# A change to a kernel

A Trainium2 kernel in Tile for eight cores. Each change is traced through the code before it is run; then its result is given, and at the end why.

## The inputs

From the reference program:

~~~python
D_MODEL = 1024
BATCH = 1
SEQ = 512
DEPTH = 2
N_META = 16
MLA_HEADS = 8
MLA_Q_RANK = 256
MLA_KV_RANK = 128
MLA_NOPE = 64
MLA_ROPE = 32
MLA_V = 64
ROPE_THETA = 10000.0
ATT_BLOCK = 128
DN_HEADS = 4
DN_DK = 128
DN_DV = 128
DN_CONV = 4
DN_CHUNK = 64
CV_CH = 512
CV_WIDTH = 31
D_FF = 2816
N_EXPERTS = 8
TOP_K = 2
D_FF_EXPERT = 1408
ALPHA = (2 * DEPTH) ** 0.25
BETA = (8 * DEPTH) ** -0.25
EPS = 1e-6
NEG_INF = -1e30
MLA_QK = MLA_NOPE + MLA_ROPE
DN_QKV = 2 * DN_HEADS * DN_DK + DN_HEADS * DN_DV
IN_SIZES = (MLA_Q_RANK, MLA_KV_RANK, MLA_ROPE, DN_QKV, DN_HEADS * DN_DV, DN_HEADS, DN_HEADS, CV_CH, CV_CH, D_MODEL, D_MODEL, D_MODEL)
IN_COLS = sum(IN_SIZES)
kernel_name = 'hybrid_gated_mla_deltanet_conformer_moe'
~~~

The reference program's inputs, by name, type and shape, before any split over the cores:

~~~text
x: bfloat16 [1, 512, 1024]
meta_tokens: bfloat16 [16, 1024]
w_in: bfloat16 [2, 1024, 6568]
mla_q_norm: bfloat16 [2, 256]
mla_w_uq: bfloat16 [2, 256, 768]
mla_kv_norm: bfloat16 [2, 128]
mla_w_ukv: bfloat16 [2, 128, 1024]
dn_conv_w: bfloat16 [2, 4, 1536]
dn_a_log: bfloat16 [2, 4]
dn_dt_bias: bfloat16 [2, 4]
dn_o_norm: bfloat16 [2, 128]
cv_dw_w: bfloat16 [2, 31, 512]
cv_dw_b: bfloat16 [2, 512]
cv_ln_g: bfloat16 [2, 512]
cv_ln_b: bfloat16 [2, 512]
w_br_mla: bfloat16 [2, 512, 1024]
w_br_dn: bfloat16 [2, 512, 1024]
w_br_cv: bfloat16 [2, 512, 1024]
w_mix_out: bfloat16 [2, 1024, 1024]
ln1_g: bfloat16 [2, 1024]
ln1_b: bfloat16 [2, 1024]
ln2_g: bfloat16 [2, 1024]
ln2_b: bfloat16 [2, 1024]
ffn_w_gate: bfloat16 [1, 1024, 2816]
ffn_w_up: bfloat16 [1, 1024, 2816]
ffn_w_down: bfloat16 [1, 2816, 1024]
moe_w_router: bfloat16 [1, 1024, 8]
moe_w_gate: bfloat16 [1, 8, 1024, 1408]
moe_w_up: bfloat16 [1, 8, 1024, 1408]
moe_w_down: bfloat16 [1, 8, 1408, 1024]
~~~

## The kernel

This version passes the check below. Parts that the changes do not touch are left out, as marked.

~~~python
import numpy as np
import ml_dtypes
import concourse.bass as bass
from concourse import mybir
BF = mybir.dt.bfloat16
HF = mybir.dt.float16
F32 = mybir.dt.float32
I32 = mybir.dt.int32
AF = mybir.ActivationFunctionType
OP = mybir.AluOpType
AX = mybir.AxisListType
G8 = [list(range(8))]
ALPHA = 4.0 ** 0.25
EPS = 1e-6
CORES = ("core_a", "core_b", "hbm")
O_Z, O_B, O_A, O_CA, O_CB, O_G = 1952, 2464, 2468, 2472, 2984, 3496
DBG = None
def input_shard_spec():
    return {
        "x": (None, CORES, None),
        "mla_w_uq": (None, None, CORES),
        "mla_w_ukv": (None, None, CORES),
        "ffn_w_gate": (None, None, CORES),
        "ffn_w_up": (None, None, CORES),
        "moe_w_gate": (None, CORES, None, None),
        "moe_w_up": (None, CORES, None, None),
        "moe_w_down": (None, CORES, None, None),
    }
def _consts():
    i = np.arange(128)
    ident = np.eye(128)
# ... lines 32 to 38 left out
    id2 = np.concatenate([np.tile(np.eye(64), (2, 1)), np.zeros((128, 64))], 1)
# ... lines 40 to 49 left out
    cs = np.zeros((8, 80, 32))
# ... lines 51 to 64 left out
        cs=cs.reshape(8 * 80, 32).astype(np.float32), eye=eye.astype(np.float32),
        io=np.broadcast_to(np.arange(1, 529), (128, 528)).astype(np.float16),
        valid=valid.reshape(256, 5).astype(np.float32),
    )
def kernel(tc, ins, outs):
    nc = tc.nc
    out = outs[0]
    V, S, P, T, Y = nc.vector, nc.scalar, nc.gpsimd, nc.tensor, nc.sync
    C = {k: nc.inline_tensor(v, name="c_" + k) for k, v in _consts().items()}
# ... lines 74 to 79 left out
    def drain(g):
        for _ in g:
            pass
    def zip_(*gs):
        gs = list(gs)
        while gs:
            for g in list(gs):
                try:
                    next(g)
                except StopIteration:
                    gs.remove(g)
            yield
    def merge(main, fill):
        for _ in main:
            next(fill, None)
            yield
    def delay(g, n):
        for _ in range(n):
            yield
        yield from g
    es = contextlib.ExitStack()
    with es:
        es.enter_context(tc.manual_schedule())
        cp = es.enter_context(tc.sbuf_pool(name="const", bufs=1))
        wp = es.enter_context(tc.sbuf_pool(name="wts", bufs=1))
        ap = es.enter_context(tc.sbuf_pool(name="act", bufs=1))
        pb = es.enter_context(tc.psum_pool(name="pb", bufs=2))
        ps = es.enter_context(tc.psum_pool(name="ps", bufs=1))
        pd = es.enter_context(tc.psum_pool(name="pd", bufs=3))
        def dn(dt=F32):
            return pd.tile([128, 512 if dt == F32 else 1024], dt, name="dn", tag="dn")
        def big():
            return pb.tile([128, 1024], F32, name="big", tag="big")
        def sm(dt=F32):
            return ps.tile([128, 512 if dt == F32 else 1024], dt, name="sm", tag="sm")
        def mm(o, l, r, st=True, sp=True):
            T.matmul(o, lhsT=l, rhs=r, start=st, stop=sp)
        def tap(name, a):
            if DBG == name:
                p, f = a.shape[0], a.free_size()
                P.dma_start(out=out[0, 0:p, 0:f], in_=a)
        x0 = ap.tile([80, 1024], BF, name="x0", tag="gR")
        Y.dma_start(out=x0[16:80, :], in_=ins["x"][0])
        Y.dma_start(out=x0[0:16, :], in_=ins["meta_tokens"][:, :])
        cm_ = cp.tile([128, 3, 128], BF, name="cm")
        S.dma_start(out=cm_[:], in_=C["cm"][:, :].rearrange("p (a b) -> p a b", a=3))
        identb, mneg, onesb = [cm_[:, i] for i in range(3)]
        cb = cp.tile([128, 8, 128], HF, name="cb")
        ident, ones, id2, sl, upi, b8, b32, b128 = [cb[:, i] for i in range(8)]
        cf = cp.tile([128, 4, 128], F32, name="cf")
        ut, msgn, onesf, idf = [cf[:, i] for i in range(4)]
        mt = cp.tile([128, 528], F32, name="mt")
        cst = cp.tile([80, 32], F32, name="cst")
        hot = cp.tile([128, 8], F32, name="hot")
        valid = cp.tile([128, 5], F32, name="valid")
        def load_consts():
            Y.dma_start(out=cb[:], in_=C["cb"][:, :].rearrange("p (a b) -> p a b", a=8))
            Y.dma_start(out=cst[:], in_=C["cs"][bass.ds(pid * 80, 80), :])
        def load_consts2():
            Y.dma_start(out=valid[:], in_=C["valid"][bass.ds(pid % 2 * 128, 128), :])
            Y.dma_start(out=cf[:], in_=C["cf"][:, :].rearrange("p (a b) -> p a b", a=4))
        def load_consts3():
            Y.dma_start(out=mt[:], in_=C["mt"][:, :])
            Y.dma_start(out=hot[:], in_=C["eye"][bass.ds(pid, 1), :].rearrange("o (p f) -> (o p) f", f=8))
        flight = []
        def wload(o, i):
            d = Y.dma_start(out=o, in_=i)
            if len(flight) >= 3:
                tc.add_manual_dep(d.ins, flight[-3].ins.name, mybir.DependencyInfo(mybir.DependencyClass.Sync, mybir.DependencyReason.DATA), reason="bounded prefetch")
            flight.append(d)
        def bc(a, n, ax):
            a = a.unsqueeze(ax)
            sh = list(a.shape)
            sh[ax] = n
            return a.to_broadcast(sh)
        def load_params():
            pr = ap.tile([128, 2, 128], BF, name="pr", tag="d_zg")
            prc = ap.tile([4, 2, 3, 128], BF, name="prc", tag="tb")
# ... lines 158 to 170 left out
            alog = cp.tile([128, 4], BF, name="alog")
# ... lines 172 to 174 left out
        ci = {nm: ap.tile([128, 292], HF, name="ci" + nm) for nm in "kqv"}
        hc = ap.tile([128, 560], HF, name="hc")
        hx = ap.tile([128, 8, 544], HF, name="hx")
        cgx = ap.tile([128, 4, 528], HF, name="cgx")
        cn = ap.tile([80, 512], HF, name="cn")
# ... lines 180 to 185 left out
        hres = ap.tile([128, 8, 80], F32, name="hres", tag="hres")
        hown = ap.tile([128, 8, 80], HF, name="hown", tag="hown")
# ... lines 188 to 194 left out
        def res0():
            for h in range(2):
                V.tensor_copy(hres[:, 4 * h:4 * h + 4, :], x0v[h])
        def gather(o, i):
            with tc.collective(replica_groups=G8, shared_outs=[o], sems=1) as cc:
                (r,) = cc.sems
                n = cc.remote_dma_broadcast_einops(o, i, remote_sem=r, repeat="R p f -> S p R f")
                cc.wait_inc(r, n, acquire=[o])
        def gather_tok(own, gx, pad=0):
            n0 = own.shape[2] - 64
            xv = gx[:, :, pad + 16:pad + 528].rearrange("p k (r x) -> p k r x", r=8)
            with tc.collective(replica_groups=G8, shared_outs=[xv], sems=1) as cc:
                n = cc.remote_dma_broadcast_einops(xv, own[:, :, n0:n0 + 64], remote_sem=cc.sems[0], repeat="R p k x -> S p k R x")
                cc.wait_inc(cc.sems[0], n, acquire=[xv])
            if n0:
                V.tensor_copy(gx[:, :, pad:pad + 16], own[:, :, 0:16])
            return gx
        def load_params2():
            pr = cp.tile([128, 2, 128], BF, name="pr2")
            P.memset(pr[:], 0.0)
            for i, n in enumerate(["cv_ln_g", "cv_ln_b"]):
                for l in range(2):
                    Y.dma_start(out=pr[4 * i:4 * i + 4, l, :].rearrange("q (r p) -> q r p", r=8),
                                in_=ins[n][l].rearrange("(r q p) -> q r p", r=8, q=4))
            for i, n in enumerate(["ln1_g", "ln1_b", "ln2_g", "ln2_b"]):
                Y.dma_start(out=pr[8 + 8 * i:16 + 8 * i, :, :], in_=ins[n][:, :].rearrange("l (a b) -> a l b", a=8))
            return pr
        def prep_params(l, pr, prc, alog):
# ... lines 223 to 226 left out
            prt = cp.tile([128, 34], F32, name=f"prt{l}")
            V.tensor_copy(prt[:, 0:12], pt[:, 128:140])
            V.tensor_copy(prt[:, 12:34], pt[:, 12:34])
            negA = cp.tile([128, 2], F32, name=f"negA{l}")
# ... lines 231 to 234 left out
        def prep_taps(prt, negA):
            dg = {}
            wst = cp.tile([128, 16, 64], HF, name="wst")
            for nm, pc in (("k", 4), ("q", 0), ("v", 8)):
                dg[nm] = cp.tile([128, 4, 128], HF, name="dg" + nm)
            def fill():
                for eng, nm, pc in ((V, "k", 4), (P, "q", 0), (P, "v", 8)):
                    for j in range(4):
                        eng.tensor_scalar(dg[nm][:, j, :], ident, prt[:, pc + j:pc + j + 1], None, op0=OP.mult)
                    if nm != "q":
                        yield
                for m in range(16):
                    P.tensor_scalar(wst[:, m, :], id2[:, 0:64], prt[:, 12 + m:13 + m], 0.5, op0=OP.mult, op1=OP.mult)
            return prt, negA, dg, wst, fill()
        def load_mixer_weights(l):
            w = ins["w_in"][l]
            W = {}
            kp = "(k p) n -> p k n"
            W["a"] = wp.tile([128, 8, 416], BF, name="wa")
            W["ba"] = wp.tile([128, 8, 2], BF, name="wba")
            def la():
                if l == 0:
                    Y.dma_start(out=W["a"][:], in_=w[:, 0:416].rearrange(kp, p=128))
                    return
                for k in range(0, 8, 2):
                    wload(W["a"][:, k:k + 2], w[k * 128:(k + 2) * 128, 0:416].rearrange(kp, p=128))
            def lc(nm, off):
                W[nm] = wp.tile([128, 8, 128], BF, name="w" + nm)
                wload(W[nm][:], w[:, bass.ds(pid // 2 * 128 + off, 128)].rearrange(kp, p=128))
# ... lines 264 to 272 left out
            W["uq"] = wp.tile([128, 2, 128], BF, name="wuq")
# ... lines 274 to 277 left out
            W["ukv"] = wp.tile([128, 128], BF, name="wukv")
# ... lines 279 to 281 left out
            W["cv"] = wp.tile([128, 8, 128], BF, name="wcv")
            wload(W["cv"][:, :, 0:64], w[:, bass.ds(pid * 64 + O_CA, 64)].rearrange(kp, p=128))
            wload(W["cv"][:, :, 64:128], w[:, bass.ds(pid * 64 + O_CB, 64)].rearrange(kp, p=128))
            W["g"] = wp.tile([128, 8, 3, 128], BF, name="wg")
# ... lines 286 to 289 left out
        def load_tail_weights(l):
            W = {}
            for n in ["cv", "mla", "dn"]:
                W[n] = wp.tile([128, 4, 1024], BF, name="wbr_" + n, tag="wbr_" + n)
                src = ins["w_br_" + n][l].rearrange("(q p) n -> q p n" if n == "dn" else "(r q p) n -> q r p n", q=4, **({} if n == "dn" else {"r": 8}))
                for q in range(4):
                    wload(W[n][:, q, :], src[q])
            W["mix"] = wp.tile([128, 8, 1024], BF, name="wmix", tag="wmix")
            src = ins["w_mix_out"][l].rearrange("(k p) n -> p k n", p=128)
            for k in range(8):
                wload(W["mix"][:, k, :], src[:, k, :])
            return W
        def rsq(src, n, nm, scale, eps=EPS):
            p = src.shape[0]
            x, y, w, r = [ap.tile([p, n], F32, name=t + nm) for t in ("rx", "ry", "rw", "rr")]
            x, y, w, r = x[:], y[:], w[:], r[:]
            V.tensor_scalar(x, src, 256.0 * scale, 256.0 * eps, op0=OP.mult, op1=OP.add)
            V.tensor_scalar(y.bitcast(I32), x.bitcast(I32), -0.5, float(0x5F3759DF), op0=OP.mult, op1=OP.add)
            V.tensor_tensor(w, x, y, op=OP.mult)
            V.tensor_tensor(r, w, y, op=OP.mult)
            V.scalar_tensor_tensor(y, r, -3.0, y, op0=OP.add, op1=OP.mult)
            V.scalar_tensor_tensor(w, r, -3.0, w, op0=OP.add, op1=OP.mult)
            V.tensor_tensor(r, w, y, op=OP.mult)
            V.scalar_tensor_tensor(y, r, -12.0, y, op0=OP.add, op1=OP.mult)
            return y
        def send(rx, src, pat, **kw):
            with tc.collective(replica_groups=G8, shared_outs=[rx[:]], sems=1) as cc:
                i_ = cc.remote_dma_broadcast_einops(rx[:], src, remote_sem=cc.sems[0], rearrange=pat, **kw)
                cc.wait_inc(cc.sems[0], i_, acquire=[rx[:]])
        TOK = "R (q p) S x -> S (R p) q x"
        def c_path(hown, W, PR):
# ... lines 321 to 323 left out
            ca = ap.tile([80, 416], F32, name="ca", tag="tg", bufs=2)
            V.tensor_copy(ca[:], c[0:80, 0:416])
            ss = ap.tile([80, 2], F32, name="ss")
            jk = ap.tile([80, 256], F32, name="jk", tag="tg", bufs=2)
            V.scalar_tensor_tensor(jk[:], ca[:, 0:256], 1.0 / 256, ca[:, 0:256], op0=OP.mult, op1=OP.mult, accum_out=ss[:, 0:1])
            V.scalar_tensor_tensor(jk[:, 0:128], ca[:, 256:384], 1.0 / 128, ca[:, 256:384], op0=OP.mult, op1=OP.mult, accum_out=ss[:, 1:2])
            t1 = ap.tile([80, 4, 16], F32, name="ropet")
# ... lines 331 to 346 left out
            cgo = ap.tile([128, 4, 80], HF, name="cgo")
# ... lines 348 to 352 left out
        def mixer(l, cpath, hx, W, WT, PR):
# ... lines 354 to 356 left out
            for n in ("mla", "cv"):
                rx[n] = ap.tile([128, 4, nt], HF, name="rx_" + n)
            rx["dn"] = ap.tile([128, 8, nt], HF, name="rx_dn")
            rx["g"] = ap.tile([128, 8, 3, nt], HF, name="rx_g")
            st = {"l": l}
            n3 = 288
            def to_rm(fn, t, src):
                fn(t[:, :, x0_:x0_ + 64], src[:, 0:512].rearrange("p (r x) -> p r x", r=8))
                if l == 0:
                    fn(t[:, :, 0:16], bc(src[:, 512:528], 8, 1))
            def proj(p, w, meta=True):
                for k in range(8):
                    mm(p[:, 0:512], w(k), hx[:, k, 32:544], k == 0, k == 7)
                    if k in (2, 5):
                        yield
                if meta:
                    for k in range(8):
                        mm(p[:, 512:528], w(k), hx[:, k, 16:32], k == 0, k == 7)
                yield
            def conformer():
                p = big()
                yield from proj(p, lambda k: W["cv"][:, k, :])
                tb = ap.tile([64, 528], F32, name="tb", tag="tb")
# ... lines 380 to 394 left out
                cR = ap.tile([64, 8, nt], HF, name="cR", tag="cR")
# ... lines 396 to 399 left out
            def gates():
                gR = ap.tile([128, 3, 8, nt], HF, name="gR", tag="gR")
                pend = None
                def fin(b, p):
                    tg = ap.tile([128, 528], F32, name="tg", tag="tg", bufs=2)
                    m_ = 528 if l == 0 else 512
                    S.activation(tg[:, 0:m_], p[:, 0:m_], AF.Tanh, scale=0.5)
                    yield
                    to_rm(lambda o, i: V.tensor_scalar(o, i, 0.5, 0.5, op0=OP.mult, op1=OP.add), gR[:, b], tg)
# ... lines 409 to 413 left out
            def mla():
# ... lines 415 to 421 left out
                qT = ap.tile([128, 528], HF, name="qT", tag="qT")
                V.tensor_tensor(qT[:], p[:, 0:528], mt[:], op=OP.mult)
                kT = ap.tile([128, 528], HF, name="kT", tag="kT")
# ... lines 425 to 436 left out
                vt = ap.tile([128, 5, 64], HF, name="vt")
                S.copy(vt[:, 0:4], p[:, 0:256].rearrange("p (c x) -> p c x", c=4))
                S.copy(vt[0:16, 4], p[0:16, 256:320])
                mR = ap.tile([64, 8, nt], HF, name="mR", tag="mR")
                def chunk(i):
# ... lines 442 to 452 left out
                    st_ = ap.tile([128, 3], F32, name="st", bufs=2)
                    V.reduce_max(st_[0:nq, 0:1], p[0:nq, 496:512 + n], axis=AX.X, negate=True)
                    yield
                    pr = ap.tile([128, 528], HF, name="pr_", tag="pr_", bufs=2)
# ... lines 457 to 467 left out
                    pts = ap.tile([128, 640], HF, name="pts", tag="pts", bufs=2)
# ... lines 469 to 488 left out
            def c3(t, n=96):
                return t[:, 0:3 * n].rearrange("p (c x) -> p c x", c=3)
            def dt(nm, n=96, p=96):
                return ap.tile([p, 3, n], HF, name="d_" + nm, tag="d_" + {"UT": "P2", "TT": "P2T", "G": "sv", "QT": "P4T", "N32": "sv", "MT": "kbe", "w": "vb", "N96": "sq"}.get(nm, nm))
            def dproj(w):
                p = dn()
                for k in range(8):
                    mm(p[:, 0:n3], w[:, k, :], hx[:, k, bass.ds(hoff, n3)], k == 0, k == 7)
                return p
            def silu(p, nm):
                t = ap.tile([128, n3], F32, name="d_th", tag="d_th", bufs=2)
                S.activation(t[:], p[:, 0:n3], AF.Tanh, scale=0.5)
                s = ap.tile([128, n3], HF, name="d_s" + nm, tag="d_s" + nm)
                V.scalar_tensor_tensor(s[:], t[:], 1.0, p[:, 0:n3], op0=OP.add, op1=OP.mult)
                return s
            def split(r, n):
                h_, l_ = ap.tile([96, n], HF, name=f"d_rh{n}"), ap.tile([96, n], HF, name=f"d_rl{n}")
                V.tensor_copy(h_[:], r)
                V.tensor_tensor(l_[:], r, h_[:], op=OP.subtract)
                return h_, l_
            def spread(p, h_, l_, o):
                for cc in range(3):
                    for t, s_ in ((h_, True), (l_, False)):
                        mm(p[:, cc * 96:(cc + 1) * 96], t[:, o + cc:o + cc + 1].to_broadcast([96, 128]), ident[0:96, 0:96], s_, not s_)
            m0, m1 = valid[:, 3:4], valid[:, 4:5]
            def zgate():
                p = dproj(W["z"])
                yield
                sz = silu(p, "z")
                zg = ap.tile([128, 3, n3], HF, name="d_zg", tag="d_zg")
                for i, m_ in ((0, m0), (1, m1)):
                    V.tensor_scalar(zg[:, i, :], sz[:], prt[:, 32:33], m_, op0=OP.mult, op1=OP.mult)
                st["zg"] = zg
                yield
            def dn_front():
# ... lines 524 to 527 left out
                bas = ap.tile([96, 3, 2], F32, name="d_bas")
# ... lines 529 to 531 left out
                d1 = ap.tile([96, 8, 3], F32, name="d_1")
# ... lines 533 to 547 left out
                def conv(nm):
                    p = dn()
                    for j in range(4):
                        mm(p[:, 0:n3], dgs[nm][:, j, :], ci[nm][:, 1 + j:1 + j + n3], j == 0, j == 3)
                    return p
                sk = silu(conv("k"), "k")
                sqk = ap.tile([128, n3], BF, name="d_qk", tag="d_N")
# ... lines 555 to 559 left out
                sqq = ap.tile([128, n3], BF, name="d_qq", tag="d_qq")
# ... lines 561 to 568 left out
                R = dn()
# ... lines 570 to 572 left out
                ssn = ap.tile([96, 6], F32, name="d_ssn")
# ... lines 574 to 579 left out
                cd = ap.tile([128, 3], F32, name="d_cd")
                V.tensor_tensor(kds, pg[0:96, 8:11], gc, op=OP.subtract)
                S.activation(cd[:], pg[:, 8:11], AF.Exp)
                EG = ap.tile([128, n3], HF, name="d_EG")
# ... lines 584 to 586 left out
                D = ap.tile([96, 3, 96], F32, name="d_D", tag="d_D")
# ... lines 588 to 594 left out
            def dn_core():
# ... lines 596 to 599 left out
                kn = ap.tile([128, n3], HF, name="d_kn")
                qn = ap.tile([128, n3], HF, name="d_qn")
# ... lines 602 to 608 left out
                def prod(pairs, m=96, n=96):
                    p = dn()
                    for cc in range(3):
                        for i, (a, b) in enumerate(pairs):
                            mm(p[0:m, cc * n:(cc + 1) * n], a if a is ident96 else a[:, cc, :], b[:, cc, :], i == 0, i == len(pairs) - 1)
                    return c3(p[0:m, :], n)
                def ev(p, nm, eng, n=96, m=96):
                    t = dt(nm, n, m)
                    S.copy(t[:], p) if eng is S else V.tensor_copy(t[:], p)
                    return t
                def msk(a, m, nm):
                    t = dt(nm)
                    V.tensor_tensor(t[:], a, bc(m[0:96, 0:96], 3, 1), op=OP.mult)
                    return t
                gml = ap.tile([96, 3, 96], F32, name="d_gml", tag="d_gml")
                for cc in range(3):
                    V.scalar_tensor_tensor(gml[:, cc, :], gm[:, cc, :], nb_[:, cc:cc + 1], sl[0:96, 0:96], op0=OP.mult, op1=OP.mult)
                N = dt("N")
# ... lines 627 to 631 left out
                E = msk(N[:], b8, "E")
                ET = msk(c3(pt[0:96, :]), b8, "ET")
                X, XT = dt("X"), dt("XT")
# ... lines 635 to 640 left out
                gmu = ap.tile([96, 3, 96], HF, name="d_gmu")
# ... lines 642 to 644 left out
                Z = ev(prod([(ident96, X), (P2T, X)]), "Z", S)
                ZT = ev(prod([(ident96, XT), (P2, XT)]), "ZT", V)
# ... lines 647 to 655 left out
                X = ev(prod([(ident96, Z), (P4T, Z)]), "X", S)
                XT = ev(prod([(ident96, ZT), (Z, P4T)]), "XT", V)
                yield
                E, ET = ev(prod([(XT, N32)]), "E", S), ev(prod([(N32, XT)]), "ET", V)
# ... lines 660 to 666 left out
                Z = ev(prod([(ident96, X), (ET, X)]), "Z", S)
                ZT = ev(prod([(ident96, XT), (X, ET)]), "ZT", V)
# ... lines 669 to 671 left out
                X = ev(prod([(ident96, Z), (E2T, Z)]), "X", S)
                XT = ev(prod([(ident96, ZT), (Z, E2T)]), "XT", V)
                yield
                E, ET = ev(prod([(XT, N96)]), "E", S), ev(prod([(N96, XT)]), "ET", V)
                yield
                qd = ap.tile([128, n3], HF, name="d_qd")
                V.tensor_tensor(qd[:], qn[:], EG[:], op=OP.mult)
                UT = ev(prod([(ident96, ET), (E, ET)]), "UT", V)
                yield
                XT = ev(prod([(ident96, XT), (X, UT)]), "TT", V)
# ... lines 682 to 688 left out
                MT = dt("MT", 128, 128)
                p = prod([(w, kd)], 128, 128)
                Sb = ap.tile([128, 128], HF, name="d_Sb", bufs=2)
# ... lines 692 to 694 left out
                QT = dt("QT", 96, 128)
# ... lines 696 to 699 left out
                for cc in (1, 2):
# ... lines 701 to 705 left out
                    Sb = ap.tile([128, 128], HF, name="d_Sb", bufs=2)
                    S.copy(Sb[:], sp_[:, 0:128])
                    yield
                Sg = ap.tile([128, 8, 128], HF, name="d_Sg", tag="tg", bufs=2)
                with tc.collective(replica_groups=G8, shared_outs=[Sg[:]], sems=1) as cc_:
                    i_ = cc_.remote_dma_broadcast_einops(Sg[:], Sb[:], remote_sem=cc_.sems[0], repeat="R p f -> S p R f")
                    cc_.wait_inc(cc_.sems[0], i_, acquire=[Sg[:]])
                pt = dn(HF)
                T.transpose(pt[:, 0:128], MT[:, 0, :], ident)
                T.transpose(pt[:, 128:256], MT[:, 1, :], ident)
                M01 = ap.tile([128, 2, 128], HF, name="d_M01")
# ... lines 717 to 722 left out
                G2 = ap.tile([128, 96], HF, name="d_G2")
# ... lines 724 to 732 left out
            def dn_out():
# ... lines 734 to 736 left out
                osq = ap.tile([128, n3], BF, name="d_osq", tag="d_qq")
                S.activation(osq[:], po[:, 0:n3], AF.Square)
                of = ap.tile([128, 2, n3], F32, name="d_of", tag="tb")
# ... lines 740 to 747 left out
                dR = ap.tile([128, 8, nt], HF, name="dR", tag="d_gml")
# ... lines 749 to 762 left out
        def ln_fm(xr, nt, gcol, bcol, prt, own_only=False):
            p = sm()
            for k in range(8):
                mm(p[:, 0:nt], onesf, xr[:, k, :], k == 0, k == 7)
            mu = ap.tile([128, 80], F32, name="lnmu")
            V.tensor_scalar(mu[:, 0:nt], p[:, 0:nt], 1.0 / 1024, None, op0=OP.mult)
            xc = ap.tile([128, 8, nt], F32, name="lnxc", tag="tb")
            V.tensor_tensor(xc[:], xr, bc(mu[:, 0:nt], 8, 1), op=OP.subtract)
            sq = ap.tile([128, 8, nt], BF, name="lnsq", tag="pts", bufs=2)
            S.activation(sq[:], xc[:], AF.Square)
            p = sm()
            for k in range(8):
                mm(p[:, 0:nt], onesb, sq[:, k, :], k == 0, k == 7)
            rs = rsq(p[:, 0:nt], nt, "ln", 1.0 / 1024)
            V.tensor_tensor(xc[:], xc[:], bc(rs, 8, 1), op=OP.mult)
            V.tensor_tensor(xc[:], xc[:], bc(prt[:, gcol:gcol + 8], nt, 2), op=OP.mult)
            ho = ap.tile([128, 8, nt], HF, name="hown", tag="hown")
            V.tensor_tensor(ho[:], xc[:], bc(prt[:, bcol:bcol + 8], nt, 2), op=OP.add)
            if own_only:
                return ho, None
            def residual():
                hr = ap.tile([128, 8, nt], F32, name="hres", tag="hres")
                V.tensor_tensor(hr[:], xc[:], bc(prt[:, bcol:bcol + 8], nt, 2), op=OP.add)
                return hr
            return ho, residual
        def m8(p, nt):
            return p[:].rearrange("p (m x) -> p m x", m=8)[:, :, 0:nt]
        def branch(rx, nt, W, b, n, src, big_):
            for m in range(8):
                for q in range(4):
                    mm(big_[:, m * 128:m * 128 + nt], W[n][:, q, m * 128:(m + 1) * 128], src[:, q, :], q == 0, q == 3)
                if m % 3 == 2:
                    yield
            yield
        def gated(rx, nt, b, p):
            t = ap.tile([128, 8, nt], F32, name=f"mg{b}", tag="tb" if b == 2 else "tg", bufs=1 if b == 2 else 2)
            V.tensor_tensor(t[:], m8(p, nt), rx["g"][:, :, b, :], op=OP.mult)
            return t
        def tail_pre(rx, nt, W, prt_, st):
# ... lines 802 to 811 left out
            mu = ap.tile([128, 80], F32, name="lnmu")
            S.mul(mu[:, 0:nt], p[:, 0:nt], 1.0 / 512)
            xc = ap.tile([128, 4, nt], F32, name="cvxc", tag="pr_", bufs=2)
            yield
            V.tensor_tensor(xc[:], cvt[:], bc(mu[:, 0:nt], 4, 1), op=OP.subtract)
            sq = ap.tile([128, 4, nt], BF, name="cvsq", tag="pts", bufs=2)
# ... lines 818 to 826 left out
            th = ap.tile([128, 4, nt], F32, name="cvth", tag="pr_", bufs=2)
            S.activation(th[:], xc[:], AF.Tanh, scale=0.5)
            V.tensor_scalar(th[:], th[:], 0.5, 0.5, op0=OP.mult, op1=OP.add)
            cvy = ap.tile([128, 4, nt], HF, name="cvy")
# ... lines 831 to 840 left out
        def tail_post(rx, nt, hres, W, st):
            dy = ap.tile([128, 4, nt], HF, name="dy")
# ... lines 843 to 847 left out
            mb = ap.tile([128, 8, nt], HF, name="mb", tag="pts", bufs=2)
# ... lines 849 to 853 left out
            xr = ap.tile([128, 8, nt], F32, name="xr", tag="gR")
# ... lines 855 to 857 left out
        W = next(g)
        load_consts()
        LP = load_params()
# ... lines 861 to 865 left out
        PRA = [prep_params(l, *LP) for l in range(2)]
# ... lines 867 to 870 left out
        WT = load_tail_weights(0)
        wgu = wp.tile([128, 2, 8, 352], BF, name="wgu", tag="wgu")
        for i, n in enumerate(["ffn_w_gate", "ffn_w_up"]):
            wload(wgu[:, i], ins[n][0].rearrange("(k p) n -> p k n", p=128))
        wdn = wp.tile([128, 22, 1024], BF, name="wdn", tag="wdn")
# ... lines 876 to 878 left out
        PRL = cp.tile([128, 2, 40], F32, name="prl")
# ... lines 880 to 882 left out
        hres = res()
        tap("h1", hres[:].rearrange("p k x -> p (k x)"))
        rh = ap.tile([128, 22, 80], HF, name="rh", tag="gR")
        for t in range(3):
# ... lines 887 to 889 left out
            for i in range(2):
                for k in range(8):
                    mm(p[0:f, i * 512:(i + 1) * 512], wgu[:, i, k, t * 128:t * 128 + f], hx[:, k, 32:544], k == 0, k == 7)
                for k in range(8):
                    mm(pm[0:f, i * 16:i * 16 + 16], wgu[:, i, k, t * 128:t * 128 + f], hx[:, k, 16:32], k == 0, k == 7)
            sg = ap.tile([128, 528], HF, name="sg", tag="cR")
            S.activation(sg[0:f, 0:512], p[0:f, 0:512], AF.Silu)
            S.activation(sg[0:f, 512:528], pm[0:f, 0:16], AF.Silu)
            hd = ap.tile([128, 8, 80], HF, name=f"hid{t}", tag=("qT", "kT", "mR")[t])
            V.tensor_tensor(hd[0:f, :, 16:80], sg[0:f, 0:512].rearrange("p (r x) -> p r x", r=8), p[0:f, 512:1024].rearrange("p (r x) -> p r x", r=8), op=OP.mult)
            V.tensor_tensor(hd[0:f, :, 0:16], bc(sg[0:f, 512:528], 8, 1), bc(pm[0:f, 16:32], 8, 1), op=OP.mult)
            d = rh[:, 8 * t:8 * t + nq, :]
            with tc.collective(replica_groups=G8, shared_outs=[d], sems=1) as cc:
                i_ = cc.remote_dma_broadcast_einops(d, hd[0:f], remote_sem=cc.sems[0], rearrange=TOK, sizes={"p": 16})
                cc.wait_inc(cc.sems[0], i_, acquire=[d])
        PR1 = prep_taps(*PRA[1])
        drain(PR1[4])
        p = big()
        for q in range(22):
            for m in range(8):
                mm(p[:, m * 128:m * 128 + 80], wdn[:, q, m * 128:(m + 1) * 128], rh[:, q, :], q == 0 and m % 4 == 0, q == 21 and m % 4 == 3)
        xr = ap.tile([128, 8, 80], F32, name="xr", tag="gR")
        V.scalar_tensor_tensor(xr[:], hres[:], ALPHA, m8(p, 80), op0=OP.mult, op1=OP.add)
        hown, res = ln_fm(xr[:], 80, 24, 32, PRL[:, 0])
        gather_tok(hown, hx, 16)
        hres = res()
        tap("h2", hres[:].rearrange("p k x -> p (k x)"))
        W = list(load_mixer_weights(1))[-1]
        WT = load_tail_weights(1)
        wr = wp.tile([128, 8, 8], BF, name="wr")
        wload(wr[:], ins["moe_w_router"][0].rearrange("(k p) e -> p k e", p=128))
        wmg = wp.tile([128, 2, 8, 1408], BF, name="wmg", tag="wdn")
        for i, n in enumerate(["moe_w_gate", "moe_w_up"]):
            src = ins[n][0, 0].rearrange("(k p) n -> p k n", p=128)
            for k in range(8):
                wload(wmg[:, i, k], src[:, k])
        rx, nt, st = mixer(1, c_path(hown, W, PR1), hx, W, WT, PR1)
        hown, res = tail_post(rx, nt, hres[:, :, 16:80], WT, st)
        pl = dn()
        for k in range(8):
            mm(pl[0:64, 0:8], hown[:, k, :], wr[:, k, :], k == 0, k == 7)
        pt = dn(HF)
        for k in range(8):
            T.transpose(pt[0:64, k * 128:(k + 1) * 128], hown[:, k, :], ident)
        r1 = ap.tile([64, 4], F32, name="rt")
        lg, l2, e1 = [ap.tile([64, 8], F32, name="lg" + n) for n in "abc"]
        gd = ap.tile([64, 8], HF, name="gd")
        V.tensor_copy(lg[:], pl[0:64, 0:8])
        xg = ap.tile([64, 1024], HF, name="xg", tag="tg", bufs=2)
        S.copy(xg[:, 0:512], pt[0:64, 0:512])
        V.tensor_copy(xg[:, 512:1024], pt[0:64, 512:1024])
        V.reduce_max(r1[:, 0:1], lg[:], axis=AX.X, negate=True)
        V.tensor_scalar(l2[:], lg[:], r1[:, 0:1], None, op0=OP.add)
        S.activation(e1[:], l2[:], AF.Exp)
# ... lines 944 to 950 left out
        V.scalar_tensor_tensor(gd[:], e1[:], r1[:, 3:4], l2[:], op0=OP.mult, op1=OP.mult)
        hxf = hx[:].rearrange("p k x -> p (k x)")
        xt = hxf[:, 0:4096].rearrange("p (q f) -> p q f", q=4)
        gx = ap.tile([128, 4, 8], HF, name="gx")
        with tc.collective(replica_groups=G8, shared_outs=[xt, gx[:]], sems=2) as cc:
            i1 = cc.remote_dma_broadcast_einops(xt, xg[:], remote_sem=cc.sems[0], repeat="R (q p) f -> S (R p) q f", sizes={"p": 16})
            i2 = cc.remote_dma_broadcast_einops(gx[:], gd[:], remote_sem=cc.sems[1], repeat="R (q p) f -> S (R p) q f", sizes={"p": 16})
            cc.wait_inc(cc.sems[0], i1, acquire=[xt])
            cc.wait_inc(cc.sems[1], i2, acquire=[gx[:]])
        hres = res()
        io = ap.tile([128, 528], HF, name="io", tag="qT")
        Y.dma_start(out=io[:], in_=C["io"][:, :])
        wmd = []
        src = ins["moe_w_down"][0, 0].rearrange("(k p) n -> p k n", p=128)
        for k, n in ((0, "mla"), (4, "dn"), (8, "cv")):
            t = wp.tile([128, 4, 1024], BF, name=f"wmd{k}", tag="wbr_" + n)
            for k2 in range(k, min(k + 4, 11)):
                wload(t[:, k2 - k], src[:, k2])
                wmd.append(t[:, k2 - k])
        gs = ap.tile([128, 4, 8], F32, name="gs")
        ge, se, cn_, ps_ = [ap.tile([128, 4], F32, name="g" + n) for n in "escp"]
        sh = ap.tile([128, 9], HF, name="gsh")
        V.tensor_tensor(gs[:], gx[:], bc(hot[:], 4, 1), op=OP.mult)
        V.reduce_sum(ge[:], gs[:], axis=AX.X)
        V.tensor_scalar(sh[:, 0:4], ge[:], 0.0, None, op0=OP.is_gt)
        V.memset(sh[:, 4:5], 0.0)
        for q in range(4):
            V.tensor_tensor(sh[:, 5 + q:6 + q], sh[:, 4 + q:5 + q], sh[:, q:q + 1], op=OP.add)
        p = dn()
        mm(p[:, 0:4], upi, sh[:, 0:4], True, False)
        mm(p[:, 0:4], ones, sh[:, 4:8], False, False)
        mm(p[:, 4:5], ones, sh[:, 8:9], False, True)
        V.tensor_tensor(ps_[:], p[:, 0:4], sh[:, 0:4], op=OP.mult)
        cnt = ap.tile([1, 1], I32, name="cnt")
        V.tensor_copy(cnt[:], p[0:1, 4:5])
        mo = wp.tile([128, 4736], HF, name="mo", tag="wgu")
        NS = 192
        hm = mo[:, 0:11 * NS].rearrange("p (t x) -> p t x", t=11)
        sel, selw = [mo[:, o:o + 4 * NS].rearrange("p (q x) -> p q x", q=4) for o in (11 * NS, 15 * NS)]
        selT = mo[:, 19 * NS:19 * NS + 1024].rearrange("p (c x) -> p c x", c=2)
        yr = wp.tile([128, 2, 8, 512], HF, name="yr", tag="wmix")
        yp, ry = yr[:, 0], yr[:, 1].rearrange("p r (m x) -> p r m x", m=8)
        yx = [wp.tile([128, 4, 512], HF, name=f"yx{i}", tag=t) for i, t in enumerate(("wa", "wg"))]
        for i in range(2):
            P.memset(yx[i][:], 0.0)
        def moe_pass(s0, n, first):
            cs = [(0, min(128, n))] + ([(128, n - 128)] if n > 128 else [])
            for q in range(4):
                V.tensor_scalar(sel[:, q, 0:n], io[:, s0:s0 + n], ps_[:, q:q + 1], None, op0=OP.is_equal)
            for q in range(4):
                P.tensor_scalar(selw[:, q, 0:n], sel[:, q, 0:n], ge[:, q:q + 1], None, op0=OP.mult)
            xs = ap.tile([128, 8, NS], HF, name="xs", tag="gR")
            for h in range(2):
                p = big()
                for k in range(4):
                    o = k // 2 * 512 + k % 2 * 256
                    for q in range(4):
                        mm(p[:, o:o + n], xt[:, q, (4 * h + k) * 128:(4 * h + k + 1) * 128], sel[:, q, 0:n], q == 0 , q == 3)
                for e in range(2):
                    (S.copy if e else V.tensor_copy)(xs[:, 4 * h + 2 * e:4 * h + 2 * e + 2, 0:n],
                                                     p[:, e * 512:(e + 1) * 512].rearrange("p (k x) -> p k x", k=2)[:, :, 0:n])
            for t in range(11):
                p = dn()
                for i in range(2):
                    for k in range(8):
                        mm(p[:, i * 256:i * 256 + n], wmg[:, i, k, t * 128:(t + 1) * 128], xs[:, k, 0:n], k == 0, k == 7)
                sg = ap.tile([128, NS], F32, name="sgm", tag="tg", bufs=2)
                S.activation(sg[:, 0:n], p[:, 0:n], AF.Silu)
                V.tensor_tensor(hm[:, t, 0:n], sg[:, 0:n], p[:, 256:256 + n], op=OP.mult)
                if t == 3:
                    for c, (c0, cn_) in enumerate(cs):
                        pt = sm(HF)
                        for q in range(4):
                            T.transpose(pt[0:cn_, q * 128:(q + 1) * 128], selw[:, q, c0:c0 + cn_], ident)
                        V.tensor_copy(selT[0:cn_, c, :].rearrange("s (r q x) -> s q r x", r=8, q=4), pt[0:cn_, 0:512].rearrange("s (q r x) -> s q r x", q=4, r=8))
            yy = [wp.tile([128, 1024], HF, name=f"yy{c}", tag=t) for c, t in enumerate(("wz", "wcv"))]
            for c, (c0, cn_) in enumerate(cs):
                p = big()
                for h in range(2):
                    for t in range(11):
                        mm(p[0:cn_, h * 512:(h + 1) * 512], hm[:, t, c0:c0 + cn_], wmd[t][:, h * 512:(h + 1) * 512], t == 0, t == 10)
                    (S.copy if h else V.tensor_copy)(yy[c][0:cn_, h * 512:(h + 1) * 512], p[0:cn_, h * 512:(h + 1) * 512])
            for m in range(8):
                p = dn()
                ym = yx[m // 4][:, m % 4, :]
                for c, (c0, cn_) in enumerate(cs):
                    mm(p[:], yy[c][0:cn_, m * 128:(m + 1) * 128], selT[0:cn_, c, :], c == 0, c == len(cs) - 1 and (not first or m % 2 == 1))
                if not first:
                    V.tensor_tensor(ym, p[:], ym, op=OP.add)
                elif m % 2:
                    V.tensor_tensor(yp[:, m, :], p[:], ym, op=OP.add)
                else:
                    mm(p[:], ident, ym, False, True)
                    S.copy(yp[:, m, :], p[:])
        nv = nc.values_load(cnt[0:1, 0:1], min_val=0, max_val=512)
        for s0, n in ((192, 192), (384, 128)):
            with tc.If(nv > s0):
                moe_pass(s0, n, False)
        moe_pass(0, 192, True)
        with tc.collective(replica_groups=G8, shared_outs=[ry], sems=4) as cc:
            for j in range(4):
                d = ry[:, :, 2 * j:2 * j + 2, :]
                i_ = cc.remote_dma_broadcast_einops(d, yp[:, 2 * j:2 * j + 2, :].rearrange("p m (s x) -> p m s x", s=8),
                                                    remote_sem=cc.sems[j], rearrange="R p m S x -> S p R m x")
                cc.wait_inc(cc.sems[j], i_, acquire=[d])
        p = dn()
        for r in range(8):
            mm(p[:], ident, ry[:, r].rearrange("p m x -> p (m x)"), r == 0, r == 7)
        xr = ap.tile([128, 8, 64], F32, name="xr", tag="gR")
        V.scalar_tensor_tensor(xr[:], hres[:], ALPHA, p[:].rearrange("p (m x) -> p m x", m=8), op0=OP.mult, op1=OP.add)
        ho, _ = ln_fm(xr[:], 64, 24, 32, PRL[:, 1], True)
        pt = sm(HF)
        for k in range(8):
            T.transpose(pt[0:64, k * 128:(k + 1) * 128], ho[:, k, :], ident)
        yo = ap.tile([64, 1024], BF, name="yo", tag="gR")
        V.tensor_copy(yo[:], pt[0:64, :])
        yg = wp.tile([64, 8, 1024], BF, name="yg", tag="wdn")
        gather(yg[:], yo[:])
        if DBG is None:
            for r in range(8):
                (Y if r % 2 else S).dma_start(out=out[0, r * 64:(r + 1) * 64, :], in_=yg[:, r, :])
~~~

## The check

Each version is built for the chip and then run in the instruction-level simulator with its race detector on. The run must end, and the outputs must be finite and agree with the reference within bounds. A version can fail by a data race, a semaphore race, a deadlock, NaN or inf, wrong values, a read of memory that it has not written, or a refusal by the build. The simulator fills memory that was never written with NaN and refuses most reads of bytes that still belong to an earlier tile. Tile gives a tile its slot at its first write; tiles of one tag take their slots in the order in which the code first writes them, while other ready work may be reordered; a deadlock over slots is found when the kernel is built.

## Change 1, to the kernel above

~~~diff
--- before.py
+++ after.py
@@ -967,6 +967,10 @@
             for k2 in range(k, min(k + 4, 11)):
                 wload(t[:, k2 - k], src[:, k2])
                 wmd.append(t[:, k2 - k])
+        gbt = []
+        for n, t in (("ln2_g", "wq"), ("ln2_b", "wv")):
+            gbt.append(wp.tile([64, 1024], BF, name="bc_" + n, tag=t))
+            wload(gbt[-1][:], ins[n][1].partition_broadcast(64))
         gs = ap.tile([128, 4, 8], F32, name="gs")
         ge, se, cn_, ps_ = [ap.tile([128, 4], F32, name="g" + n) for n in "escp"]
         sh = ap.tile([128, 9], HF, name="gsh")
@@ -983,89 +987,97 @@
         V.tensor_tensor(ps_[:], p[:, 0:4], sh[:, 0:4], op=OP.mult)
         cnt = ap.tile([1, 1], I32, name="cnt")
         V.tensor_copy(cnt[:], p[0:1, 4:5])
-        mo = wp.tile([128, 4736], HF, name="mo", tag="wgu")
-        NS = 192
-        hm = mo[:, 0:11 * NS].rearrange("p (t x) -> p t x", t=11)
-        sel, selw = [mo[:, o:o + 4 * NS].rearrange("p (q x) -> p q x", q=4) for o in (11 * NS, 15 * NS)]
-        selT = mo[:, 19 * NS:19 * NS + 1024].rearrange("p (c x) -> p c x", c=2)
+        mo = wp.tile([128, 4800], HF, name="mo", tag="wgu")
+        mt_ = wp.tile([128, 2816], HF, name="mt_", tag="wa")
+        xs_ = wp.tile([128, 2560], HF, name="xs", tag="wg")
+        yy = [wp.tile([128, 1024], HF, name=f"yy{c}", tag=t) for c, t in enumerate(("wz", "wcv", "wk"))]
         yr = wp.tile([128, 2, 8, 512], HF, name="yr", tag="wmix")
         yp, ry = yr[:, 0], yr[:, 1].rearrange("p r (m x) -> p r m x", m=8)
-        yx = [wp.tile([128, 4, 512], HF, name=f"yx{i}", tag=t) for i, t in enumerate(("wa", "wg"))]
-        for i in range(2):
-            P.memset(yx[i][:], 0.0)
         def moe_pass(s0, n, first):
-            cs = [(0, min(128, n))] + ([(128, n - 128)] if n > 128 else [])
+            cs = [(c, min(128, n - c)) for c in range(0, n, 128)]
+            hm = mo[:, 0:11 * n].rearrange("p (t x) -> p t x", t=11)
+            sel = mo[:, 11 * n:15 * n].rearrange("p (q x) -> p q x", q=4)
+            selT = mt_[:, 0:512 * len(cs)].rearrange("p (c x) -> p c x", c=len(cs))
+            selw = mt_[:, 1536:1536 + 4 * n].rearrange("p (q x) -> p q x", q=4)
+            xs = xs_[:, 0:8 * n].rearrange("p (k x) -> p k x", k=8)
             for q in range(4):
-                V.tensor_scalar(sel[:, q, 0:n], io[:, s0:s0 + n], ps_[:, q:q + 1], None, op0=OP.is_equal)
+                V.tensor_scalar(sel[:, q, :], io[:, s0:s0 + n], ps_[:, q:q + 1], None, op0=OP.is_equal)
             for q in range(4):
-                P.tensor_scalar(selw[:, q, 0:n], sel[:, q, 0:n], ge[:, q:q + 1], None, op0=OP.mult)
-            xs = ap.tile([128, 8, NS], HF, name="xs", tag="gR")
-            for h in range(2):
+                P.tensor_scalar(selw[:, q, :], sel[:, q, :], ge[:, q:q + 1], None, op0=OP.mult)
+            kb = 2 if n <= 256 else 1
+            for h in range(0, 8, 2 * kb):
                 p = big()
-                for k in range(4):
-                    o = k // 2 * 512 + k % 2 * 256
-                    for q in range(4):
-                        mm(p[:, o:o + n], xt[:, q, (4 * h + k) * 128:(4 * h + k + 1) * 128], sel[:, q, 0:n], q == 0 , q == 3)
                 for e in range(2):
-                    (S.copy if e else V.tensor_copy)(xs[:, 4 * h + 2 * e:4 * h + 2 * e + 2, 0:n],
-                                                     p[:, e * 512:(e + 1) * 512].rearrange("p (k x) -> p k x", k=2)[:, :, 0:n])
+                    for j in range(kb):
+                        k = h + e * kb + j
+                        for q in range(4):
+                            mm(p[:, e * 512 + j * 256:e * 512 + j * 256 + n], xt[:, q, k * 128:(k + 1) * 128], sel[:, q, :], q == 0, q == 3)
+                    pv = p[:, e * 512:(e + 1) * 512].rearrange("p (j x) -> p j x", j=kb)[:, :, 0:n]
+                    (S.copy if e else V.tensor_copy)(xs[:, h + e * kb:h + (e + 1) * kb, :], pv)
             for t in range(11):
-                p = dn()
+                p, uo = (dn(), 256) if n <= 256 else (big(), 512)
                 for i in range(2):
                     for k in range(8):
-                        mm(p[:, i * 256:i * 256 + n], wmg[:, i, k, t * 128:(t + 1) * 128], xs[:, k, 0:n], k == 0, k == 7)
-                sg = ap.tile([128, NS], F32, name="sgm", tag="tg", bufs=2)
-                S.activation(sg[:, 0:n], p[:, 0:n], AF.Silu)
-                V.tensor_tensor(hm[:, t, 0:n], sg[:, 0:n], p[:, 256:256 + n], op=OP.mult)
+                        mm(p[:, i * uo:i * uo + n], wmg[:, i, k, t * 128:(t + 1) * 128], xs[:, k, :], k == 0, k == 7)
+                sg = ap.tile([128, n], F32, name="sgm", tag="tg", bufs=2)
+                S.activation(sg[:], p[:, 0:n], AF.Silu)
+                V.tensor_tensor(hm[:, t, :], sg[:], p[:, uo:uo + n], op=OP.mult)
                 if t == 3:
-                    for c, (c0, cn_) in enumerate(cs):
+                    for c, (c0, nc_) in enumerate(cs):
                         pt = sm(HF)
                         for q in range(4):
-                            T.transpose(pt[0:cn_, q * 128:(q + 1) * 128], selw[:, q, c0:c0 + cn_], ident)
-                        V.tensor_copy(selT[0:cn_, c, :].rearrange("s (r q x) -> s q r x", r=8, q=4), pt[0:cn_, 0:512].rearrange("s (q r x) -> s q r x", q=4, r=8))
-            yy = [wp.tile([128, 1024], HF, name=f"yy{c}", tag=t) for c, t in enumerate(("wz", "wcv"))]
-            for c, (c0, cn_) in enumerate(cs):
-                p = big()
+                            T.transpose(pt[0:nc_, q * 128:(q + 1) * 128], selw[:, q, c0:c0 + nc_], ident)
+                        V.tensor_copy(selT[0:nc_, c, :].rearrange("s (r q x) -> s q r x", r=8, q=4),
+                                      pt[0:nc_, 0:512].rearrange("s (q r x) -> s q r x", q=4, r=8))
+            for c, (c0, nc_) in enumerate(cs):
                 for h in range(2):
+                    p = dn()
                     for t in range(11):
-                        mm(p[0:cn_, h * 512:(h + 1) * 512], hm[:, t, c0:c0 + cn_], wmd[t][:, h * 512:(h + 1) * 512], t == 0, t == 10)
-                    (S.copy if h else V.tensor_copy)(yy[c][0:cn_, h * 512:(h + 1) * 512], p[0:cn_, h * 512:(h + 1) * 512])
+                        mm(p[0:nc_, :], hm[:, t, c0:c0 + nc_], wmd[t][:, h * 512:(h + 1) * 512], t == 0, t == 10)
+                    (S.copy if h else V.tensor_copy)(yy[c][0:nc_, h * 512:(h + 1) * 512], p[0:nc_, :])
             for m in range(8):
                 p = dn()
-                ym = yx[m // 4][:, m % 4, :]
-                for c, (c0, cn_) in enumerate(cs):
-                    mm(p[:], yy[c][0:cn_, m * 128:(m + 1) * 128], selT[0:cn_, c, :], c == 0, c == len(cs) - 1 and (not first or m % 2 == 1))
+                for c, (c0, nc_) in enumerate(cs):
+                    mm(p[:], yy[c][0:nc_, m * 128:(m + 1) * 128], selT[0:nc_, c, :], c == 0, c == len(cs) - 1)
                 if not first:
-                    V.tensor_tensor(ym, p[:], ym, op=OP.add)
-                elif m % 2:
-                    V.tensor_tensor(yp[:, m, :], p[:], ym, op=OP.add)
+                    V.tensor_tensor(yp[:, m, :], p[:], yp[:, m, :], op=OP.add)
                 else:
-                    mm(p[:], ident, ym, False, True)
-                    S.copy(yp[:, m, :], p[:])
-        nv = nc.values_load(cnt[0:1, 0:1], min_val=0, max_val=512)
-        for s0, n in ((192, 192), (384, 128)):
-            with tc.If(nv > s0):
-                moe_pass(s0, n, False)
+                    (V.tensor_copy if m % 2 else S.copy)(yp[:, m, :], p[:])
         moe_pass(0, 192, True)
+        idA = ap.tile([128, 128], F32, name="idA", tag="kT")
+        V.tensor_scalar(idA[:], idf, ALPHA, None, op0=OP.mult)
+        pf = big()
+        for k in range(8):
+            mm(pf[0:64, k * 128:(k + 1) * 128], hres[:, k, :], idA[:], k % 4 == 0, False)
+        with tc.If(nc.values_load(cnt[0:1, 0:1], min_val=0, max_val=512) > 192):
+            moe_pass(192, 320, False)
         with tc.collective(replica_groups=G8, shared_outs=[ry], sems=4) as cc:
             for j in range(4):
                 d = ry[:, :, 2 * j:2 * j + 2, :]
                 i_ = cc.remote_dma_broadcast_einops(d, yp[:, 2 * j:2 * j + 2, :].rearrange("p m (s x) -> p m s x", s=8),
                                                     remote_sem=cc.sems[j], rearrange="R p m S x -> S p R m x")
                 cc.wait_inc(cc.sems[j], i_, acquire=[d])
-        p = dn()
-        for r in range(8):
-            mm(p[:], ident, ry[:, r].rearrange("p m x -> p (m x)"), r == 0, r == 7)
-        xr = ap.tile([128, 8, 64], F32, name="xr", tag="gR")
-        V.scalar_tensor_tensor(xr[:], hres[:], ALPHA, p[:].rearrange("p (m x) -> p m x", m=8), op0=OP.mult, op1=OP.add)
-        ho, _ = ln_fm(xr[:], 64, 24, 32, PRL[:, 1], True)
-        pt = sm(HF)
-        for k in range(8):
-            T.transpose(pt[0:64, k * 128:(k + 1) * 128], ho[:, k, :], ident)
+        for m in range(8):
+            for r in range(8):
+                mm(pf[0:64, m * 128:(m + 1) * 128], ry[:, r, m, :], ident, False, m % 4 == 3 and r == 7)
+        bs = ap.tile([64, 2, 6], F32, name="bs")
+        mv = ap.tile([64, 2], F32, name="mv")
+        for h in range(2):
+            V.bn_stats(bs[:, h, :], pf[0:64, h * 512:(h + 1) * 512])
+        V.bn_aggr(mv[:], bs[:])
+        xn = hxf[0:64, 0:2048].bitcast(F32)
         yo = ap.tile([64, 1024], BF, name="yo", tag="gR")
-        V.tensor_copy(yo[:], pt[0:64, :])
-        yg = wp.tile([64, 8, 1024], BF, name="yg", tag="wdn")
-        gather(yg[:], yo[:])
+        yg = wp.tile([64, 2, 8, 512], BF, name="yg", tag="wdn")
+        V.scalar_tensor_tensor(xn, pf[0:64, :], mv[:, 0:1], gbt[0][:], op0=OP.subtract, op1=OP.mult)
+        rs = rsq(mv[:, 1:2], 1, "f", 1.0)
+        for h in range(2):
+            hs = slice(h * 512, (h + 1) * 512)
+            V.scalar_tensor_tensor(yo[:, hs], xn[:, hs], rs[:, 0:1], gbt[1][:, hs], op0=OP.mult, op1=OP.add)
+        with tc.collective(replica_groups=G8, shared_outs=[yg[:]], sems=2) as cc:
+            i_ = [cc.remote_dma_broadcast_einops(yg[:, h], yo[:, h * 512:(h + 1) * 512], remote_sem=cc.sems[h], repeat="R p f -> S p R f") for h in range(2)]
+            for h in range(2):
+                cc.wait_inc(cc.sems[h], i_[h], acquire=[yg[:, h]])
         if DBG is None:
-            for r in range(8):
-                (Y if r % 2 else S).dma_start(out=out[0, r * 64:(r + 1) * 64, :], in_=yg[:, r, :])
+            for h in range(2):
+                for r in range(0, 8, 2):
+                    (S if r % 4 else Y).dma_start(out=out[0, r * 64:(r + 2) * 64, h * 512:(h + 1) * 512].rearrange("(r p) f -> p r f", r=2), in_=yg[:, h, r:r + 2, :])
~~~

### Trace

1. The diff, hunk by hunk.
 - Hunk 1: two `gbt` tiles, [64,1024] BF, tags `wq` and `wv`, loaded with `wload` from `ln2_g`/`ln2_b` row 1.
 - Scratch: `mo` grows to 4800; `mt_` takes tag `wa`, `xs_` tag `wg`, and three `yy` take `wz`, `wcv`, `wk`. `yx` and its memsets go.
 - `moe_pass`: views depend on n; `kb` is 2 or 1; gate/up uses `big()` for n > 256; `yy` products use `dn()`.
 - Order: pass (0,192) runs first, then `idA` (tag `kT`) and `pf = big()`, then one conditional pass (192,320).
 - Tail: the `ry` sum lands token-major in `pf`; then `bn_stats`, `bn_aggr`, `xn` over `hx`, `rsq`, `yo`.
 - Output: `yg` as [64,2,8,512] with two semaphores, and eight output DMAs.

2. Do the new views fit?
 - n=192: `hm` 0:2112, `sel` 2112:2880, two chunks, `selT` 0:1024, `selw` 1536:2304, `xs` 0:1536.
 - n=320: `hm` 0:3520, `sel` 3520:4800, chunks 128/128/64, `selT` 0:1536, `selw` 1536:2816, `xs` 0:2560. The two largest views end exactly at their tile ends.
 - Bytes: `mo` 9600 against `wgu` 2*8*352*2 = 11264; `mt_` 5632 against `wa` 6656; `xs_` 5120 against `wg` 6144; `yy` 2048 against 8*128*2 = 2048 in `wcv`. All fit.
 - `lc` names tiles `"w" + nm` at 2048 bytes, which matches `wk`, `wq`, `wv`, `wz`. Its calls are in left-out lines of `load_mixer_weights`, so those names are not guessed at further.

3. Does every routed token still have a slot? The old passes covered 0–192, 192–384 and 384–512; the new ones cover 0–192 and 192–512. `io[:, 192:512]` lies within 528 columns and holds 193..512, so 1-based positions up to 512 match. The condition `> 192` covers the remainder.

4. The gather loop by hand.
 - n=192, kb=2: h=0 and h=4. At h=0, e=1, j=1, k=3 and the output starts at column 768; the copy goes to `xs[:, 2:4]`. At h=4, e=1 the copy goes to `xs[:, 6:8]`.
 - n=320, kb=1: h=0,2,4,6; at h=6, e=1, k=7, columns 512:832, one bank; `pv` has j=1.
 - With kb=2, does the start for j=1 spoil j=0? It clears bits, not data, and the j=0 group is already complete. Columns 0:448 of each half are written and only 0:192 of each 256 are read. No NaN is read.

5. Gate/up. n=192 puts gate at 0:192 and up at 256:448 of one `dn` bank. n=320 puts them at 0:320 and 512:832 of `big`, so each matmul stays in one bank. `sg` needs 1280 bytes against `tg` tiles of 2112. The multiply has one PSUM input.

6. Chunks. For the third, `selw[:, q, 256:320]` transposes to `pt[0:64, ...]`; `selT[0:64, 2, :]` is written and then read on 0:64 only. `yy[2]` is written on 0:64 and read on 0:64, all inside the conditional pass. With n=192 it is never touched, so it takes its slot inside the block. Its predecessor under that tag is a mixer weight whose readers precede it in the code, so no cycle appears.

7. Does removing `yx` leave `yp` unwritten? No: pass 0 runs unconditionally with `first=True` and its eight copies write all of `yp`. The conditional pass then does `V.tensor_tensor(yp[:, m, :], p[:], yp[:, m, :])`, an exact in-place overlap with one PSUM operand. Even blocks come from ScalarE, and Tile tracks that dependency.

8. Can `pf` starve the pool? `pb` has two 4 KiB slots. Pass 0 uses two `big` tiles, read out by `xs` copies. `pf` then takes one slot and is held until `xn`. In the conditional pass 4+11 `big` tiles follow. Each is consumed by its own copies or by Silu and multiply, none of which needs `pf`, so the other slot turns over 15 times. Slots come from a free pool, not a fixed rotation, so the second of the 15 does not wait for `pf`. `dn` and `sm` have their own pools. No cycle is formed.

9. Accumulation in `pf`. k=0 starts bank 0; k=1..3 find clear bits and overwrite. k=4 starts bank 1. Held across the block, these banks belong to `pf`, and `first_mm` elsewhere clears only its own bank, as the Trainium skill says of the zero region. Then m=0..7, r=0..7 use start False with bits set, so they add; stop falls at m=3 and m=7 with r=7. Row x, column k*128+p receives ALPHA*hres[p,k,x] plus the sum over r of `ry[p,r,k,x]`, the value of the old `xr`. Operands are F32 with F32, then HF with HF, each pair alike.

10. Who writes `idA`'s source? `idf` is slice 3 of `cf`, loaded by `load_consts2`; its contents and the call are in left-out lines (`_consts` among them). `idA` needs 512 bytes against 1056 for `kT`, whose users all come earlier. ScalarE or PE never reads it before the V write that Tile orders.

11. Statistics. `bn_stats` reads 512 fp32 from one PSUM bank per call into `bs[:, h, :]`; both halves are written before `bn_aggr`, which gives mean and variance in `mv`. The Trainium skill does not give these operands' limits. Reads of `pf` follow the last matmul into their bank under Tile's tracking, so a bank collision is excluded.

12. Scale. `rsq` with scale 1.0 forms x = 256*(var+eps). Its steps give -2*y1, then 16*y2, so the result is 1/sqrt(var+eps). The old path divided a sum by 1024, so the variance agrees. `gbt` holds row 1 of `ln2_g`/`ln2_b`, which the old columns 24 and 32 of `PRL[:, 1]` addressed, given rows 8+8*i. `load_params2` loads these inputs into BF over the same queue kind, so no cast is asked for.

13. `xn` is 2048 HF columns on 64 partitions seen as 1024 F32, over `xt`. Does a reader remain? The last readers are the `sel` matmuls, including the conditional ones, and `pf` itself needs `yp` from that block. The remote writes to `xt` were waited for long before. One PSUM input, all starts at partition 0. Closed.

14. Final exchange. Each half has its own semaphore and its own bytes `yg[:, h]`; both sends precede the waits, and neither increment can meet the other's wait. `yg` is 16384 bytes under `wdn`, whose `wmg` is 45056. Output rows r*64..(r+2)*64 split with r outer as `yg[:, h, r:r+2, :]`; r=0,2,4,6 and h=0,1 cover 512x1024 once.

15. `wload` waits. The two `gbt` loads depend on loads three back, which wait on branch-weight readers finished before. No load waits on something behind it in the queue.

16. No fault survives. The riskiest access is `pf`, held in `big` through the conditional block; it is closed by the free-pool slots and by each inner `big` being consumed in its own iteration. What remains uncertain is the left-out tag names and the builder's view of the new statistics calls. The forecast is a pass.

Verdict before the run: it passes the check (chance of passing: 80 in 100).

### Result

The version deadlocked.

~~~text
concourse.bass_interp.DeadlockException: Deadlock detected!
Tile big_3331 (needed by I-3322, BassTileConditionalBlock from kernel.py::1052) is waiting for a slot of tag 'big' (without tag= or offset=, a tile's tag is its name) of pool 'pb' (bufs=2); only 1 of that tag's slots is held (by big_3299), but this control-flow block can't start until as many are free as its body uses.
If the tiles on a line above must be live at the same time, raise bufs= for their tag or give some of them another tag.
Core 0, ins I-3731, InstRemoteDMABroadcastHostgenTriggerAnt from kernel.py::1054 deadlocked waiting for instruction I-3322, BassTileConditionalBlock from kernel.py::1052 to start in instruction I-3731
Core 0, ins I-3732, InstRegisterAlu from kernel.py::1054 deadlocked waiting for instruction I-3731, InstRemoteDMABroadcastHostgenTriggerAnt from kernel.py::1054 to start in instruction I-3732
Core 0, ins I-3733, InstRemoteDMABroadcastHostgenTriggerAnt from kernel.py::1057 deadlocked waiting for instruction I-3700, InstTensorTensor from kernel.py::1043 to complete in instruction I-3733
Core 0, ins I-3733, InstRemoteDMABroadcastHostgenTriggerAnt from kernel.py::1057 deadlocked waiting for instruction I-3695, InstTensorTensor from kernel.py::1043 to complete in instruction I-3733
Core 0, ins I-3733, InstRemoteDMABroadcastHostgenTriggerAnt from kernel.py::1057 deadlocked waiting for instruction I-3731, InstRemoteDMABroadcastHostgenTriggerAnt from kernel.py::1054 to complete in instruction I-3733
Core 0, ins I-3733, InstRemoteDMABroadcastHostgenTriggerAnt from kernel.py::1057 deadlocked waiting for instruction I-3732, InstRegisterAlu from kernel.py::1054 to start in instruction I-3733
Core 0, ins I-3734, InstRemoteWaitInc from kernel.py::1059 deadlocked waiting for instruction I-3731, InstRemoteDMABroadcastHostgenTriggerAnt from kernel.py::1054 to complete in instruction I-3734
[cut]
~~~

## Trying a fix

The message says that the conditional block at line 1052 needs slots of tag `big` in pool `pb` (bufs=2), for `big_3331`, while `big_3299` holds one; this block can't start until as many are free as its body uses. The holder is `pf`: it is first written by the `hres` matmuls in front of `tc.If` and last read by the `scalar_tensor_tensor` into `xn`, behind the block. The body's 15 `big` tiles rotate over both slots. `pf` also waits, through the `ry` sum, for `yp`, which the block writes, so the wait is circular. Step 8 counted slots turning over inside the body, not the demand at its start. `pf = big()` with its early writes set it off. While the body uses `big` as it does, a repair must leave both slots free. PSUM's eight banks are all pooled (4+1+3), so first writing `pf` behind the block fits best.

~~~diff
--- before.py
+++ after.py
@@ -1047,9 +1047,9 @@
         idA = ap.tile([128, 128], F32, name="idA", tag="kT")
         V.tensor_scalar(idA[:], idf, ALPHA, None, op0=OP.mult)
+        with tc.If(nc.values_load(cnt[0:1, 0:1], min_val=0, max_val=512) > 192):
+            moe_pass(192, 320, False)
         pf = big()
         for k in range(8):
             mm(pf[0:64, k * 128:(k + 1) * 128], hres[:, k, :], idA[:], k % 4 == 0, False)
-        with tc.If(nc.values_load(cnt[0:1, 0:1], min_val=0, max_val=512) > 192):
-            moe_pass(192, 320, False)
         with tc.collective(replica_groups=G8, shared_outs=[ry], sems=4) as cc:
             for j in range(4):
~~~

Before the block only the `big` tiles of `moe_pass(0, 192, True)` remain, each freed by its copies, so both slots come free. `pf` then takes one with no later `big` user. `idA` stays in front under `kT`, which the body does not use. The sums and flags keep their order, and no space is added. The deadlock may have hidden a fault in the first write of `yy[2]` inside the block, the statistics calls or the half-wise final exchange, none of which has run. Chance of passing: 80 in 100.

The patched version passed the check.

The pass confirms that `pf`, held across the block, kept it from starting, and that the statistics calls and the split exchange hold in the check; it was not run on a chip. For `yy[2]` the pass shows that its slot inside the block can be had. Whether any core counted more than 192 tokens, so that the block's body ran, is not printed, so the pass alone does not show that the values of the 320-wide pass are right. The patch cures the fault for the check. It gives up the place of the `hres` matmuls ahead of the block: they now come behind it, beside the exchange into `ry`. Lowering the body's own demand for `big` is another place to mend.

## Why change 1 failed

Tile schedules an `If` block as one discrete unit, and here as many slots of tag `big` as its body uses must be free before it starts, even if the tiles inside take turns. Before the change the `If` bodies used `big()` too, but no `big` tile was live across them: the passes read theirs out with copies, and the final sum took a `dn()` tile after both blocks.

On a chip. The build stops while the instructions are being ordered, so no program exists and nothing reaches a chip.

The trace in hindsight. Step 8 went wrong. It asked the right question and counted the body's tiles correctly, 2 in pass 0 and 4+11 in the conditional pass. It then closed with "the other slot turns over 15 times. Slots come from a free pool, not a fixed rotation". That treats the inside of an `If` as straight-line code where one free slot is enough, which was assumed without checking. Step 16 named this very access as the riskiest and closed it with the same argument. The patched version leaves the body as it is and only writes `pf` later, so the body's own turnover was not the trouble.

Four slips without effect: step 2 says that the two largest views end at their tile ends, but `hm`, the largest, stops at 3520 of 4800, and it is `sel`, `selw` and `xs` that end there; step 4 says columns 0:448 of each half are written, but 192:256 is a gap; step 5 gives `tg` tiles as 2112 bytes, yet `gated` puts a [128,8,80] F32 tile of 2560 bytes there; step 10 gives 1056 bytes for `kT`, yet `hid1` takes 1280 there.

To carry over. When a change keeps a tile that the block's body does not use live across a `tc.If`, and the body's own tiles of that tag hold no slot yet, compare the slots left free in its tag with all the slots that the block's body uses, because the block needs them free before it starts. Reuse inside the body does not lower that need to one slot here.
